# A change to a kernel

A Trainium2 kernel in Tile. Each change is traced through the code before it is run; then its result is given, and at the end why.

## The reference

~~~python
import jax, jax.numpy as jnp
from jax import lax
import numpy as np
D_MODEL = 1024
BATCH = 1
SEQ = 1024
DEPTH = 1
PLE_DIM = 256
POOL_GROUPS = 4
POOL_WIDTH = D_MODEL // 2
POOL_GROUP_DIM = POOL_WIDTH // POOL_GROUPS
POOL_WINDOWS = (2, 4, 8, 16)
MAX_WINDOW = 16
LRU_WIDTH = D_MODEL
LRU_HEADS = 8
LRU_HEAD_DIM = LRU_WIDTH // LRU_HEADS
CONV_WIDTH = 4
LRU_C = 8.0
N_BRANCHES = 2
D_FF = ((8 * D_MODEL // 3 + 255) // 256) * 256
RMS_EPS = 1e-6
IN_COLS = POOL_WIDTH + 2 * LRU_WIDTH + N_BRANCHES * D_MODEL
kernel_name = "hybrid_pool_rglru_gated_block"
def rms_norm(x, g):
    xf = x.astype(jnp.float32)
    return xf * lax.rsqrt(jnp.mean(xf * xf, axis=-1, keepdims=True) + RMS_EPS) * g.astype(jnp.float32)
def causal_multiscale_pool(z, w_grp, scale):
    B, S, _ = z.shape
    zf = z.astype(jnp.float32)
    csum = jnp.cumsum(zf, axis=1)
    csum_pad = jnp.pad(csum, ((0, 0), (MAX_WINDOW, 0), (0, 0)))
    pos = jnp.arange(S)
    outs = []
    for g, w in enumerate(POOL_WINDOWS):
        lo, hi = g * POOL_GROUP_DIM, (g + 1) * POOL_GROUP_DIM
        cur = csum[:, :, lo:hi]
        prev = csum_pad[:, MAX_WINDOW - w:MAX_WINDOW - w + S, lo:hi]
        count = jnp.minimum(pos + 1, w).astype(jnp.float32)[None, :, None]
        outs.append((cur - prev) / count - zf[:, :, lo:hi])
    pooled = jnp.stack(outs, axis=2)
    mixed = jnp.einsum('bsgc,gcd->bsgd', pooled, w_grp.astype(jnp.float32))
    return mixed.reshape(B, S, POOL_WIDTH) * scale.astype(jnp.float32)
def _linear_recurrence_combine(earlier, later):
    a1, b1 = earlier
    a2, b2 = later
    return a1 * a2, a2 * b1 + b2
def rglru_branch(z_x, z_g, conv_w, conv_b, w_rg, b_rg, w_ig, b_ig, lam):
    B, S, _ = z_x.shape
    f32 = jnp.float32
    xc = lax.conv_general_dilated(
        z_x.astype(f32), conv_w.astype(f32)[:, None, :], window_strides=(1,),
        padding=[(CONV_WIDTH - 1, 0)], dimension_numbers=('NWC', 'WIO', 'NWC'),
        feature_group_count=LRU_WIDTH) + conv_b.astype(f32)
    xh = xc.reshape(B, S, LRU_HEADS, LRU_HEAD_DIM)
    r = jax.nn.sigmoid(jnp.einsum('bshi,hij->bshj', xh, w_rg.astype(f32)) + b_rg.astype(f32)).reshape(B, S, LRU_WIDTH)
    ig = jax.nn.sigmoid(jnp.einsum('bshi,hij->bshj', xh, w_ig.astype(f32)) + b_ig.astype(f32)).reshape(B, S, LRU_WIDTH)
    log_a = -LRU_C * r * jax.nn.softplus(-lam.astype(f32))
    a = jnp.exp(log_a)
    mult = jnp.sqrt(jnp.maximum(1.0 - jnp.exp(2.0 * log_a), 0.0))
    mult = jnp.where((jnp.arange(S) == 0)[None, :, None], 1.0, mult)
    b = mult * ig * xc
    _, h = lax.associative_scan(_linear_recurrence_combine, (a, b), axis=1)
    return h * jax.nn.gelu(z_g.astype(f32))
def setup_inputs(seed: int = 0) -> dict:
    key = jax.random.key(seed)
    ks = jax.random.split(key, 32)
    f32 = jnp.float32
    nrm = lambda k, shape, fan_in: jax.random.normal(k, shape, f32) * (fan_in ** -0.5)
    gain = lambda k, shape: 1.0 + 0.02 * jax.random.normal(k, shape, f32)
    small = lambda k, shape: 0.02 * jax.random.normal(k, shape, f32)
    u = jax.random.uniform(ks[14], (DEPTH, LRU_WIDTH), f32, 0.9, 0.999)
    s = u ** (1.0 / LRU_C)
    lru_lambda = jnp.log(s) - jnp.log1p(-s)
    return {
        "x": jax.random.normal(ks[0], (BATCH, SEQ, D_MODEL), f32),
        "p": jax.random.normal(ks[1], (DEPTH, BATCH, SEQ, PLE_DIM), f32),
        "norm1_g": gain(ks[2], (DEPTH, D_MODEL)),
        "w_in": nrm(ks[3], (DEPTH, D_MODEL, IN_COLS), D_MODEL),
        "b_gate": small(ks[4], (DEPTH, N_BRANCHES, D_MODEL)),
        "pool_w": nrm(ks[5], (DEPTH, POOL_GROUPS, POOL_GROUP_DIM, POOL_GROUP_DIM), POOL_GROUP_DIM),
        "pool_scale": 1.0 + 0.1 * jax.random.normal(ks[6], (DEPTH, POOL_WIDTH), f32),
        "pool_proj": nrm(ks[7], (DEPTH, POOL_WIDTH, D_MODEL), POOL_WIDTH),
        "conv_w": nrm(ks[8], (DEPTH, CONV_WIDTH, LRU_WIDTH), CONV_WIDTH),
        "conv_b": small(ks[9], (DEPTH, LRU_WIDTH)),
        "w_rg": nrm(ks[10], (DEPTH, LRU_HEADS, LRU_HEAD_DIM, LRU_HEAD_DIM), LRU_HEAD_DIM),
        "b_rg": small(ks[11], (DEPTH, LRU_HEADS, LRU_HEAD_DIM)),
        "w_ig": nrm(ks[12], (DEPTH, LRU_HEADS, LRU_HEAD_DIM, LRU_HEAD_DIM), LRU_HEAD_DIM),
        "b_ig": small(ks[13], (DEPTH, LRU_HEADS, LRU_HEAD_DIM)),
        "lru_lambda": lru_lambda,
        "lru_proj": nrm(ks[15], (DEPTH, LRU_WIDTH, D_MODEL), LRU_WIDTH),
        "w_out": nrm(ks[16], (DEPTH, D_MODEL, D_MODEL), D_MODEL),
        "norm2_g": gain(ks[17], (DEPTH, D_MODEL)),
        "w_ffn_in": nrm(ks[18], (DEPTH, D_MODEL, 2 * D_FF), D_MODEL),
        "w_ffn_out": nrm(ks[19], (DEPTH, D_FF, D_MODEL), D_FF),
        "ple_norm_g": gain(ks[20], (DEPTH, D_MODEL)),
        "w_ple_gate": nrm(ks[21], (DEPTH, D_MODEL, D_MODEL), D_MODEL),
        "w_ple_proj": nrm(ks[22], (DEPTH, PLE_DIM, D_MODEL), PLE_DIM),
        "final_g": gain(ks[23], (D_MODEL,)),
    }
def reference(x, p, norm1_g, w_in, b_gate, pool_w, pool_scale, pool_proj, conv_w, conv_b,
              w_rg, b_rg, w_ig, b_ig, lru_lambda, lru_proj, w_out, norm2_g, w_ffn_in,
              w_ffn_out, ple_norm_g, w_ple_gate, w_ple_proj, final_g):
    B, S, _ = x.shape
    f32 = jnp.float32
    h = x.astype(f32)
    for i in range(DEPTH):
        u = rms_norm(h, norm1_g[i])
        z = u @ w_in[i].astype(f32)
        z_pool, z_lru, z_gelu, z_gate = jnp.split(
            z, [POOL_WIDTH, POOL_WIDTH + LRU_WIDTH, POOL_WIDTH + 2 * LRU_WIDTH], axis=-1)
        y_pool = causal_multiscale_pool(z_pool, pool_w[i], pool_scale[i]) @ pool_proj[i].astype(f32)
        y_lru = rglru_branch(z_lru, z_gelu, conv_w[i], conv_b[i], w_rg[i], b_rg[i],
                             w_ig[i], b_ig[i], lru_lambda[i]) @ lru_proj[i].astype(f32)
        gates = jax.nn.sigmoid(z_gate.reshape(B, S, N_BRANCHES, D_MODEL) + b_gate[i].astype(f32))
        merged = gates[:, :, 0, :] * y_pool + gates[:, :, 1, :] * y_lru
        h = h + merged @ w_out[i].astype(f32)
        v = rms_norm(h, norm2_g[i])
        g_ff, u_ff = jnp.split(v @ w_ffn_in[i].astype(f32), 2, axis=-1)
        h = h + (jax.nn.silu(g_ff) * u_ff) @ w_ffn_out[i].astype(f32)
        e = p[i].astype(f32) @ w_ple_proj[i].astype(f32)
        ple_gate = jax.nn.sigmoid(rms_norm(h, ple_norm_g[i]) @ w_ple_gate[i].astype(f32))
        h = h + ple_gate * e
    return rms_norm(h, final_g).astype(x.dtype)
_drawn_inputs = setup_inputs
def setup_inputs(seed=0):
    import zlib
    import numpy as np
    out = dict(_drawn_inputs(seed))
    spreads = {}
    factors = {'norm1_g': 5.045,
     'b_gate': 8.0,
     'b_rg': 8.0,
     'b_ig': 8.0,
     'norm2_g': 4.582,
     'ple_norm_g': 8.0,
     'final_g': 2.904}
    for name, (base, spread) in spreads.items():
        noise = np.random.default_rng([zlib.crc32(name.encode()), seed]).standard_normal(out[name].shape)
        drawn = base * np.exp(spread * noise) if base else spread * noise
        out[name] = __import__('jax').numpy.asarray(drawn.astype(out[name].dtype))
    for name, factor in factors.items():
        out[name] = (out[name] * factor).astype(out[name].dtype)
    return out
~~~

## The kernel

This version passes the check below.

~~~python
from collections import deque
from contextlib import ExitStack
import concourse.bass as bass
import concourse.tile as tile
from concourse import mybir
from concourse._compat import with_exitstack
F32 = mybir.dt.float32
BF16 = mybir.dt.bfloat16
F32R = mybir.dt.float32r
AF = mybir.ActivationFunctionType
ALU = mybir.AluOpType
ET = mybir.EngineType
P = 128
D = 1024
T = 1024
H = 512
KD = D // P
DFF = 2816
NJ = DFF // P
PLE = 256
KP = PLE // P
NG = 4
NH = 8
EPS = 1e-6
LRU_C = 8.0
NA = 51
NWARM = 10
NFIRST = 4
NHOLD = 4
CHUNKS = ((0, 3), (3, 7), (7, 11))
AHEAD = 3
LOADS = 2
RATE = 0.5
C_G1, C_BG, C_PS, C_CW, C_CB, C_BR, C_BI, C_LAM, C_G2, C_G3, C_GF = (
    0, 8, 24, 28, 60, 68, 76, 84, 92, 100, 108)
NCONST = 116
PRODUCT = {1: ("A11", "B11", "A"), 2: ("A12", "B21", "B"), 3: ("S4", "B22", "C"),
           4: ("A22", "T4", "A"), 5: ("S1", "T1", "C"), 6: ("S2", "T2", "A"), 7: ("S3", "T3", "A")}
class Unit:
    def __init__(self, wops, emit, post=None, pre=None, us=2.7):
        self.wops, self.emit, self.post, self.pre, self.us = wops, emit, post, pre, us
        self.ahead, self.loads = AHEAD, LOADS
        self.early = None
@with_exitstack
def hybrid_block(ctx: ExitStack, tc: tile.TileContext, xT, pT, vec, w_in, w_rgig, w_pool,
                 w_pproj, w_lru, w_out, w_fin, w_fout, w_pg, w_pp, outT):
    nc = tc.nc
    act, dve, pool, pe = nc.scalar, nc.vector, nc.gpsimd, nc.tensor
    cp = ctx.enter_context(tc.tile_pool(name="cp", bufs=1))
    ap_ = ctx.enter_context(tc.tile_pool(name="ap", bufs=1))
    dp = ctx.enter_context(tc.tile_pool(name="dp", bufs=1, space=bass.MemoryType.DRAM))
    pp = ctx.enter_context(tc.tile_pool(name="pp", bufs=8, space=bass.MemoryType.PSUM))
    ctx.enter_context(tc.manual_schedule(engines={ET.PE, ET.SP, ET.DVE, ET.Activation, ET.Pool}))
    def at(name, dt=F32):
        return ap_.tile([P, T], dt, name=name, tag="a", bufs=NA)
    def ps():
        return pp.tile([P, H], F32, name="ps", tag="ps")
    def spill(name):
        return dp.tile([P, T], F32, name=name, tag=name)
    LOW, HIGH = slice(0, H), slice(H, T)
    def store(out, x):
        pool.dma_start(out, x)
    warm = cp.tile([P, H], BF16, name="warm")
    dve.memset(warm, 1.0)
    wps = ps()
    for _ in range(NWARM):
        pe.matmul(wps, warm[:, :P], warm, start=True, stop=True)
    cv = cp.tile([P, NCONST], F32, name="cv")
    mean = cp.tile([P, 1], F32, name="mean")
    pool.memset(mean, 1.0 / D)
    ident = cp.tile([P, P], F32, name="ident")
    pool.memset(ident, 1.0)
    pool.affine_select(ident, ident, pattern=[[-1, P]], compare_op=ALU.is_equal, fill=0.0, base=0,
                       channel_multiplier=1)
    icnt = cp.tile([P, 16], F32, name="icnt")
    for t in range(16):
        pool.memset(icnt[:, t:t + 1], 1.0 / (t + 1))
    def col(base, i):
        return cv[:, base + i:base + i + 1]
    def hi(op, x):
        act.copy(op[:, :x.shape[1]], x)
    def lo(op, x):
        n = x.shape[1]
        dve.tensor_tensor(op[:, H:H + n], x, op[:, :n].bitcast(F32), ALU.subtract)
    def split(x, name):
        ops = at(name, F32R), at(name, F32R)
        for op, s in zip(ops, (LOW, HIGH)):
            hi(op, x[:, s])
        for op, s in zip(ops, (LOW, HIGH)):
            lo(op, x[:, s])
        return ops
    def split_scaled(x, scale, name):
        ops = at(name, F32R), at(name, F32R)
        for op, s in zip(ops, (LOW, HIGH)):
            act.activation(op[:, :H], x[:, s], AF.Copy, scale=scale)
        for op, s in zip(ops, (LOW, HIGH)):
            dve.scalar_tensor_tensor(op[:, H:], x[:, s], scale, op[:, :H].bitcast(F32), ALU.mult,
                                     ALU.subtract)
        return ops
    class Raw:
        def __init__(self, src):
            self.src, self.tile = src, None
        def load(self):
            if self.tile is None:
                n = self.src.shape[-1]
                self.tile = at("wr")
                nc.sync.dma_start(self.tile[:, :n], self.src)
    class Direct:
        def __init__(self, raw, a, b):
            self.raw, self.a, self.b = raw, a, b
        def load(self):
            self.raw.load()
        def first(self):
            self.x = self.raw.tile[:, self.a:self.b]
            self.op = at("w", F32R)
            hi(self.op, self.x)
        def second(self):
            lo(self.op, self.x)
            del self.x
    class PairOf:
        def __init__(self, src1, src2, shared, j):
            self.r1, self.r2 = Raw(src1), Raw(src2)
            self.shared, self.j = shared, j
            self.n = src1.shape[-1] // 2
        def place(self, name):
            n = self.n
            if name == "S2":
                t = self.shared[self.j // 2]
                return t[:, :n] if self.j % 2 == 0 else t[:, H:H + n]
            r, right = {"A11": (self.r1, 0), "S3": (self.r1, 0), "A12": (self.r1, 1), "S4": (self.r1, 1),
                        "A21": (self.r2, 0), "S1": (self.r2, 0), "A22": (self.r2, 1)}[name]
            return r.tile[:, right * n:(right + 1) * n]
        def operand(self, name):
            if name == "S2" and self.j // 2 not in self.shared:
                self.shared[self.j // 2] = at("s2")
            for f, out, a, b in {"S1": ((dve.tensor_sub, "S3", "A11", "A21"),
                                        (dve.tensor_add, "S1", "A21", "A22")),
                                 "S2": ((dve.tensor_sub, "S2", "A22", "S3"),),
                                 "S4": ((dve.tensor_sub, "S4", "A12", "S2"),)}.get(name, ()):
                f(self.place(out), self.place(a), self.place(b))
            return at("w", F32R), self.place(name)
    class Sum:
        def __init__(self, pair, name):
            self.pair, self.name = pair, name
        def load(self):
            if self.name in ("A11", "A12"):
                self.pair.r1.load()
            else:
                self.pair.r2.load()
        def first(self):
            self.op, self.x = self.pair.operand(self.name)
            hi(self.op, self.x)
        def second(self):
            lo(self.op, self.x)
            del self.x
    def mm3(bank, wop, c, xop, first, last, more=False):
        a, b = wop[:, c * P:(c + 1) * P], wop[:, H + c * P:H + (c + 1) * P]
        pe.matmul(bank, a, xop[:, :H], start=first, stop=False, skip_group_check=more)
        pe.matmul(bank, a, xop[:, H:], start=False, stop=False, skip_group_check=more)
        pe.matmul(bank, b, xop[:, :H], start=False, stop=last, skip_group_check=more)
    def mm6(banks, wop, c, xops, first, last):
        a, b = wop[:, c * P:(c + 1) * P], wop[:, H + c * P:H + (c + 1) * P]
        for w, s, f, e in ((a, LOW, first, False), (a, HIGH, False, False), (b, LOW, False, last)):
            for bank, xop in zip(banks, xops):
                pe.matmul(bank, w, xop[:, s], start=f, stop=e)
    background = deque()
    have = set()
    credit = [0.0]
    def step(g):
        try:
            return next(g)
        except StopIteration:
            background.remove(g)
            return 0.0
    def run_background(us):
        credit[0] = min(credit[0] + us, 3.0)
        waiting = []
        while credit[0] > 0:
            g = next((g for g in list(background)[:2] if g not in waiting), None)
            if g is None:
                return
            cost = step(g)
            if cost is None:
                waiting.append(g)
            else:
                credit[0] -= cost
                if g in background and len(background) > 1 and background[0] is g:
                    background[0], background[1] = background[1], background[0]
    def force(*keys):
        while any(k not in have for k in keys):
            assert background or inserted, keys
            for g in list(background)[:2]:
                step(g)
            while inserted:
                u = inserted.popleft()
                u.emit()
                u.post()
    def finish(g):
        for _ in g:
            pass
    units = []
    inserted = deque()
    def drive():
        wseq, place = [], {}
        for u in units:
            for w in u.wops:
                if id(w) not in place:
                    place[id(w)] = len(wseq)
                    wseq.append(w)
        loaded = made = done = 0
        at_w = -1
        before = None
        def after():
            if before is not None and before.post is not None:
                before.post()
        for u in units:
            while inserted:
                after()
                before = inserted.popleft()
                before.emit()
            after()
            before = u
            if u.early is not None:
                u.early()
            for w in u.wops:
                at_w = max(at_w, place[id(w)])
            last = min(at_w + u.ahead, len(wseq) - 1)
            while loaded < len(wseq) and loaded <= last + 1 + u.loads:
                wseq[loaded].load()
                loaded += 1
            while done < made and done <= last:
                wseq[done].second()
                done += 1
            while made < len(wseq) and made <= last + 1:
                wseq[made].first()
                made += 1
            while done <= at_w:
                wseq[done].second()
                done += 1
            if u.pre is not None:
                u.pre()
            run_background(u.us * RATE)
            u.emit()
        after()
    def add_square(x, ss, first):
        if first:
            act.activation(ss, x, AF.Square)
        else:
            sq = at("sq")
            act.activation(sq, x, AF.Square)
            dve.tensor_add(ss, ss, sq)
    class Rstd:
        def __init__(self, ss, t0=0, t1=T):
            self.ss, self.t0, self.t1, self.n = ss, t0, t1, (t1 - t0) // P
        def sums(self, last=None):
            n = self.n
            m = ps()
            for i in range(n):
                t = self.t0 + i * P
                pe.matmul(m[:, i:i + 1], self.ss[:, t:t + P], mean, start=True, stop=last is None)
                if last is not None:
                    pe.matmul(m[:, i:i + 1], last[:, i * P:(i + 1) * P], mean, start=False, stop=True)
            sm = cp.tile([P, 3, 8], F32, name="sm", tag="sm", bufs=3)
            v, r, t = (sm[:, i, :n] for i in range(3))
            dve.tensor_scalar(v, m[:, :n], EPS, None, ALU.add)
            act.activation(t, v, AF.Sqrt)
            dve.reciprocal(r, t)
            dve.tensor_mul(t, r, r)
            dve.tensor_mul(t, t, v)
            dve.tensor_scalar(t, t, -0.5, 1.5, ALU.mult, ALU.add)
            dve.tensor_mul(r, r, t)
            self.v, self.r = v, r
        def spread(self, r=None, keep=True):
            r = self.r if r is None else r
            rep = at("rstd") if keep else None
            for b in range(0, self.n, 4):
                bank = ps()
                n = min(4, self.n - b)
                for i in range(n):
                    pe.matmul(bank[:, i * P:(i + 1) * P],
                              r[:, b + i:b + i + 1].broadcast_to([P, P]), ident, start=True, stop=True)
                if not keep:
                    return bank
                act.copy(rep[:, self.t0 + b * P:self.t0 + (b + n) * P], bank[:, :n * P])
            return rep
    class Acts:
        def __init__(self, nk=4):
            self.op, self.a, self.b, self.done, self.nk = {}, {}, {}, set(), nk
            self.steps = [(n, k, s) for n in ORDER for k, s in
                          [(0, 0)] + [p for k in range(1, nk) for p in ((k, 0), (k - 1, 1))] + [(nk - 1, 1)]]
        def source(self, name, k):
            t = (self.b if name in ("B21", "B22") else self.a)[k]
            return t[:, HIGH if name in ("B22", "T3") else LOW]
        def run(self, name, k, second):
            if (name, k, second) in self.done:
                return
            self.done.add((name, k, second))
            x = self.source(name, k)
            if second:
                lo(self.op[name, k], x)
                return
            a = self.a[k]
            if name == "T1":
                dve.tensor_sub(x, a[:, HIGH], x)
            elif name == "T2":
                b = self.b[k]
                dve.tensor_sub(x, b[:, HIGH], x)
                dve.tensor_sub(a[:, HIGH], b[:, HIGH], a[:, HIGH])
            elif name == "T4":
                dve.tensor_sub(x, self.b[k][:, LOW], x)
            self.op[name, k] = at("x" + name, F32R)
            hi(self.op[name, k], x)
        def make(self, name, part=1.0):
            mine = [s for s in self.steps if s[0] == name]
            for s in mine[:-int(-len(mine) * part // 1)]:
                self.run(*s)
    ORDER = ("B11", "T1", "T2", "B21", "T3", "B22", "T4")
    QS = (1, 5, 6, 2, 7, 3, 4)
    def strassen(acts, pairs, out_of, pre=None, nk=4, last=None, groups=None):
        ws = []
        banks = {}
        outs = {}
        n = len(pairs)
        groups = groups or [3] + [2] * ((n - 6) // 2) + [3]
        for size in groups:
            shared = {}
            ws += [PairOf(*p, shared, j) for j, p in enumerate(pairs[len(ws):len(ws) + size])]
        def unit(i, q, where, j, size):
            wname, xname, bname = PRODUCT[q]
            w = Sum(ws[i], wname)
            def emit():
                if (i, bname) not in banks:
                    banks[i, bname] = ps()
                bank = banks[i, bname]
                first = q in (1, 2, 5)
                for k in range(nk):
                    mm3(bank, w.op, k, acts.op[xname, k], first and k == 0, k == nk - 1,
                        not first)
            def post():
                if i not in outs:
                    outs[i] = out_of(i)
                outs[i](q, banks[i, bname])
            u = Unit([w], emit, post, us=0.68 * nk)
            if pre is not None and where == 0:
                u.pre = lambda: pre(q, j, size)
            elif last is not None and where == len(groups) - 1:
                u.pre = lambda: last(q, j, size)
            return u
        i = 0
        for where, size in enumerate(groups):
            units.extend(unit(i + j, q, where, j, size) for q in QS for j in range(size))
            i += size
    def some_operands(acts, k, names):
        for name in names:
            if name == "T2":
                acts.run("T1", k, 0)
                acts.run("T1", k, 1)
            acts.run(name, k, 0)
            yield {"T1": 0.7, "T2": 1.4, "T4": 0.7}.get(name, 0.1)
            yield None
            acts.run(name, k, 1)
            yield 0.7
    def prepare(acts):
        def pre(q, j, size):
            at_q = QS.index(q)
            if j == 0:
                acts.make(ORDER[at_q])
            if at_q + 1 < len(ORDER):
                acts.make(ORDER[at_q + 1], part=(j + 1) / size)
        return pre
    class Plain:
        def __init__(self, then1, then2):
            self.then = then1, then2
            self.z, self.left = None, {2, 3}
        def __call__(self, q, bank):
            if self.z is None:
                self.z = at("z"), at("z")
            self.left.discard(q)
            z1, z2 = self.z
            if q == 1:
                act.copy(z1[:, LOW], bank)
            elif q == 2:
                dve.tensor_add(z1[:, LOW], z1[:, LOW], bank)
            elif q == 6:
                act.copy(z1[:, HIGH], bank)
            elif q == 3:
                dve.tensor_add(z1[:, HIGH], z1[:, HIGH], bank)
            elif q == 5:
                act.copy(z2[:, HIGH], bank)
            elif q == 7:
                dve.tensor_add(z2[:, HIGH], z2[:, HIGH], bank)
            else:
                act.copy(z2[:, LOW], bank)
                self.then[1](z2)
            if q in (2, 3) and not self.left:
                self.then[0](z1)
    ps_raw = [at("pr") for _ in range(KP)]
    xk = [at("x") for _ in range(KD)]
    wpp_ops = [Direct(Raw(w_pp[m]), 0, PLE) for m in range(KD)]
    act.dma_start(cv, vec)
    for k in range(KD):
        nc.sync.dma_start(xk[k], xT[k])
    for k in range(KP):
        nc.sync.dma_start(ps_raw[k], pT[k])
        wpp_ops[k].load()
    for k in range(KP, KD):
        wpp_ops[k].load()
    ss1 = at("ss")
    for k in range(KD):
        add_square(xk[k], ss1, k == 0)
    pops = [(at("p", F32R), at("p", F32R)) for _ in ps_raw]
    for k in range(KP):
        for i in (0, 1):
            for f in (hi, lo):
                f(pops[k][i], ps_raw[k][:, (LOW, HIGH)[i]])
        wpp_ops[k].first()
        wpp_ops[k].second()
    for w in wpp_ops[KP:]:
        w.first()
        w.second()
    e_spill = [spill(f"e{m}") for m in range(KD)]
    norm1 = Rstd(ss1)
    state = {}
    def ple_unit(m):
        banks = []
        w = wpp_ops[m]
        def emit():
            if m == 0:
                norm1.sums()
            banks.extend((ps(), ps()))
            for k in range(KP):
                if k == 1 and m == 2:
                    state["rstd1"] = norm1.spread()
                for bank, xop in zip(banks, pops[k]):
                    mm3(bank, w.op, k, xop, k == 0, k == KP - 1)
        def post():
            e = at("e")
            act.copy(e[:, LOW], banks[0])
            act.copy(e[:, HIGH], banks[1])
            store(e_spill[m], e)
        u = Unit([], emit, post)
        if m < 2:
            u.ahead, u.loads = -2, 6
        else:
            u.ahead = min(2 * m - 4, AHEAD)
        return u
    beside = [ple_unit(m) for m in range(NFIRST, KD)]
    for m in range(NFIRST):
        units.append(ple_unit(m))
    xa = Acts()
    def normed(x, g):
        dve.scalar_tensor_tensor(x, x, g, state["rstd1"], ALU.mult, ALU.mult)
    prepare_x = prepare(xa)
    def pre_z(q, j, size):
        if q == 1 and j:
            for k in (2 * j - 2, 2 * j - 1):
                normed(xk[4 + k], col(C_G1, 4 + k))
                xa.b[k] = xk[4 + k]
        prepare_x(q, j, size)
        if q == 4:
            have.add("xa")
    sc = cp.tile([P, 8, NH], F32, name="sc")
    e_, d_, s_, s2, acc, mx, nsp, psp = (sc[:, i, :] for i in range(8))
    def softplus():
        while "xa" not in have:
            yield None
        lam = cv[:, C_LAM:C_LAM + NH]
        act.activation(e_, lam, AF.Abs)
        act.activation(e_, e_, AF.Exp, scale=-1.0)
        pool.tensor_scalar(d_, e_, 2.0, None, ALU.add)
        yield None
        dve.reciprocal(d_, d_)
        pool.tensor_mul(s_, e_, d_)
        pool.tensor_mul(s2, s_, s_)
        pool.tensor_scalar(acc, s2, 1.0 / 17, 1.0 / 15, ALU.mult, ALU.add)
        for q in (13, 11, 9, 7, 5, 3, 1):
            pool.tensor_mul(acc, acc, s2)
            pool.tensor_scalar(acc, acc, 1.0 / q, None, ALU.add)
        pool.tensor_mul(acc, acc, s_)
        pool.tensor_scalar(mx, lam, -1.0, 0.0, ALU.mult, ALU.max)
        pool.tensor_add(acc, acc, acc)
        pool.tensor_add(acc, acc, mx)
        pool.tensor_scalar(nsp, acc, -LRU_C, None, ALU.mult)
        pool.tensor_scalar(psp, acc, LRU_C, None, ALU.mult)
        yield 0.4
    def kept_operands(a, b, out, k, key):
        acts = Acts(1)
        acts.a[0], acts.b[0] = a, b
        for name in ORDER:
            acts.run(name, 0, 0)
            yield {"T1": 0.7, "T2": 1.4, "T4": 0.7}.get(name, 0.1)
            yield None
            acts.run(name, 0, 1)
            store(out[name, k], acts.op.pop((name, 0)).bitcast(F32))
            yield 0.7
        have.add((key, k))
    class Loaded:
        def __init__(self, src, key, k0, n, order, begin, step):
            self.src, self.key, self.k0, self.op = src, key, k0, {}
            self.order, self.begin, self.step, self.units = order, begin, step, 0
        def load_some(self, every=False):
            n = len(self.order) if every else int((self.units - self.begin) / self.step) + 1
            self.units += 1
            for name, k in self.order[len(self.op):max(n, 0)]:
                force((self.key, self.k0 + k))
                self.op[name, k] = at("l" + name, F32R)
                nc.sync.dma_start(self.op[name, k].bitcast(F32), self.src[name, self.k0 + k])
    gl_spill = [spill(f"gl{c}") for c in range(NH)]
    y_spill = [spill(f"y{c}") for c in range(NH)]
    g_spill = [spill(f"g{i}") for i in range(16)]
    m_spill = [spill(f"mx{i}") for i in range(NG)]
    def chain(c, z):
        while "xa" not in have:
            yield None
        if c % 2:
            for _ in range(5):
                yield None
        xc = at("xc")
        act.activation(xc, z, AF.Identity, scale=col(C_CW, 3 * NH + c), bias=col(C_CB, c))
        yield None
        for j in (2, 1, 0):
            d = 3 - j
            dve.scalar_tensor_tensor(xc[:, d:], z[:, :T - d], col(C_CW, j * NH + c), xc[:, d:],
                                     ALU.mult, ALU.add)
            if j == 2:
                wr = at("wrg")[:, :2 * P]
                nc.sync.dma_start(wr, w_rgig[c])
            yield 1.3
        w = at("wrgo", F32R)
        xo = {0: at("xc0", F32R)}
        hi(w, wr)
        hi(xo[0], xc[:, LOW])
        yield None
        lo(w, wr)
        lo(xo[0], xc[:, LOW])
        yield 1.1
        r, ig = at("r"), at("ig")
        def half(h):
            banks = []
            def emit():
                banks.extend((ps(), ps()))
                for i in (0, 1):
                    mm3(banks[i], w, i, xo[h], True, True)
            def post():
                s = (LOW, HIGH)[h]
                act.activation(r[:, s], banks[0], AF.Sigmoid, bias=col(C_BR, c))
                act.activation(ig[:, s], banks[1], AF.Sigmoid, bias=col(C_BI, c))
                have.add(("rg", c, h))
            return Unit([], emit, post)
        yield None
        inserted.append(half(0))
        xo[1] = at("xc1", F32R)
        hi(xo[1], xc[:, HIGH])
        yield None
        lo(xo[1], xc[:, HIGH])
        yield 0.7
        yield None
        inserted.append(half(1))
        while ("rg", c, 1) not in have:
            yield None
        th, q = at("th"), at("q")
        act.activation(th, r, AF.Tanh, scale=psp[:, c:c + 1])
        act.activation(r, r, AF.Exp, scale=nsp[:, c:c + 1])
        act.activation(q, r, AF.Square)
        dve.tensor_mul(ig, ig, xc)
        yield 1.2
        yield None
        dve.scalar_tensor_tensor(th, q, 1.0, th, ALU.add, ALU.mult)
        dve.tensor_scalar(th, th, 0.0, None, ALU.max)
        yield 1.9
        act.activation(th, th, AF.Sqrt)
        pool.memset(th[:, 0:1], 1.0)
        while ("gl", c) not in have:
            yield None
        gl = at("gl")
        nc.sync.dma_start(gl, gl_spill[c])
        yield None
        dve.tensor_mul(ig, ig, th)
        yield 1.2
        dve.tensor_tensor_scan(ig, r, ig, 0.0, ALU.mult, ALU.add)
        yield 2.3
        dve.tensor_mul(ig, ig, gl)
        yield 1.2
        store(y_spill[c], ig)
        have.add(("y", c))
    wpo = {}
    def pooling(gi, z):
        while "xa" not in have:
            yield None
        w = 2 << gi
        cur = z
        for i in range(gi + 1):
            d = 1 << i
            nxt = at("ws")
            pool.tensor_copy(nxt[:, :d], cur[:, :d])
            dve.tensor_add(nxt[:, d:], cur[:, d:], cur[:, :T - d])
            cur = nxt
            yield 1.3
        wr = at("wrp")[:, :P]
        nc.sync.dma_start(wr, w_pool[:, gi * P:(gi + 1) * P])
        dve.tensor_mul(cur[:, :w], cur[:, :w], icnt[:, :w])
        dve.tensor_sub(cur[:, :w], cur[:, :w], z[:, :w])
        dve.scalar_tensor_tensor(cur[:, w:], cur[:, w:], 1.0 / w, z[:, w:], ALU.mult, ALU.subtract)
        yield 1.6
        wo = at("wpo", F32R)
        xo = {0: at("pl0", F32R)}
        hi(wo, wr)
        hi(xo[0], cur[:, LOW])
        yield None
        lo(wo, wr)
        lo(xo[0], cur[:, LOW])
        yield 0.9
        mx_ = at("mx")
        def half(h):
            bank = []
            def emit():
                bank.append(ps())
                mm3(bank[0], wo, 0, xo[h], True, True)
            def post():
                act.activation(mx_[:, (LOW, HIGH)[h]], bank[0], AF.Copy, scale=col(C_PS, gi))
                if h == 1:
                    store(m_spill[gi], mx_)
                    have.add(("mx", gi))
            return Unit([], emit, post)
        yield None
        inserted.append(half(0))
        xo[1] = at("pl1", F32R)
        hi(xo[1], cur[:, HIGH])
        yield None
        lo(xo[1], cur[:, HIGH])
        yield 0.7
        yield None
        inserted.append(half(1))
        yield 0.1
    ZP, ZL, ZG, ZS = 0, 4, 12, 20
    def then(i):
        def lru(z):
            background.append(chain(i - ZL, z))
            if i == ZL + NH - 1:
                background.append(begin_mixed())
        def pool_(z):
            background.append(pooling(i, z))
        def gelu(z):
            act.activation(z, z, AF.Gelu_apprx_tanh)
            store(gl_spill[i - ZG], z)
            have.add(("gl", i - ZG))
        def gate(z):
            act.activation(z, z, AF.Sigmoid, bias=col(C_BG, i - ZS))
            store(g_spill[i - ZS], z)
        return gate if i >= ZS else gelu if i >= ZG else lru if i >= ZL else pool_
    zs = []
    rest = [(ZS + i, ZS + i + 1) for i in range(0, 16, 2)]
    rest[1:1] = [(ZP, ZP + 1)]
    rest[3:3] = [(ZP + 2, ZP + 3)]
    for c in range(0, NH, 2):
        zs += [(ZL + c, ZL + c + 1), (ZG + c, ZG + c + 1)] + rest[:2]
        rest = rest[2:]
    zs += rest
    background.append(softplus())
    def last_z(q, j, size):
        if q == 6:
            have.add("free")
    strassen(xa, [(w_in[a], w_in[b]) for a, b in zs],
             lambda i: Plain(then(zs[i][0]), then(zs[i][1])), pre_z, last=last_z)
    def early():
        for k in range(4):
            normed(xk[k], col(C_G1, k))
            xa.a[k] = xk[k]
            xa.run("B11", k, 0)
            if k:
                xa.run("B11", k - 1, 1)
        xa.run("B11", 3, 1)
    units[NFIRST].early = early
    for i, u in enumerate(beside):
        units.insert(NFIRST + 1 + 2 * i, u)
    def plain(srcs, nk, xs_of, done, pre=None, side=1, order=None):
        order = order or range(nk)
        mine = {}
        for m, src in enumerate(srcs):
            raws = Raw(src)
            banks = {}
            parts = [(a, min(a + 4, nk)) for a in range(0, nk, 4)]
            for a, b in parts:
                w = Direct(raws, a * P, b * P)
                def emit(m=m, w=w, a=a, b=b, banks=banks):
                    if a == 0:
                        banks[m] = ps(), ps()
                    xs = xs_of()
                    for k in order[a:b]:
                        mm6(banks[m], w.op, k % 4, xs[k], k == order[0], k == order[-1])
                def post(m=m, b=b, banks=banks):
                    if b == nk:
                        done(m, banks[m])
                def before(m=m, a=a):
                    if pre is not None:
                        pre(m, a)
                mine[m, a] = Unit([w], emit, post, before, us=1.36 * (b - a))
        seq = [(m, a) for a, b in parts for m in range(side)]
        seq += [(m, a) for m in range(side, len(srcs)) for a, b in parts]
        units.extend(mine[i] for i in seq)
    mixed, ys = {}, {}
    t0 = {}
    gate_of = {}
    def load_gate(i):
        gate_of[i] = at("g")
        nc.sync.dma_start(gate_of[i], g_spill[i])
    def reload(src, into, key, name):
        x = at(name)
        nc.sync.dma_start(x, src)
        yield None
        yield None
        ops = into[key] = at(name, F32R), at(name, F32R)
        hi(ops[0], x[:, LOW])
        hi(ops[1], x[:, HIGH])
        yield None
        lo(ops[0], x[:, LOW])
        lo(ops[1], x[:, HIGH])
        have.add((name, "op", key))
        yield 1.4
    def begin_mixed():
        while "free" not in have or any(("mx", g) not in have for g in range(NG)):
            yield None
        for gi in range(NG):
            background.append(reload(m_spill[gi], mixed, gi, "mx"))
        load_gate(0)
    def pre_pproj(m, a):
        if m == 0:
            force(*[("y", c) for c in range(NH)], *[("mx", "op", g) for g in range(NG)])
            for c in range(NH):
                background.append(reload(y_spill[c], ys, c, "y"))
        if m + 1 < KD:
            load_gate(m + 1)
    def done_pproj(m, banks):
        g = gate_of.pop(m)
        for b, s in zip(banks, (LOW, HIGH)):
            dve.tensor_mul(g[:, s], g[:, s], b)
        t0[m] = g
    plain([w_pproj[m] for m in range(KD)], NG, lambda: mixed, done_pproj, pre_pproj)
    ma = Acts()
    def pre_lru(m, a):
        if m == 0 and a == 0:
            force(*[("y", "op", c) for c in range(4)])
            load_gate(8)
        if m == 0 and a == 4:
            force(*[("y", "op", c) for c in range(4, NH)])
        if a == 0 and m + 1 < KD:
            load_gate(8 + m + 1)
    def done_lru(m, banks):
        g = gate_of.pop(8 + m)
        for b, s in zip(banks, (LOW, HIGH)):
            dve.tensor_mul(g[:, s], g[:, s], b)
        dve.tensor_add(g, g, t0.pop(m))
        if m % 2 == 0:
            ma.a[m // 2] = g
            background.append(some_operands(ma, m // 2, ("B11", "T1")))
        else:
            ma.b[m // 2] = g
            background.append(some_operands(ma, m // 2, ("T2", "B21")))
    plain([w_lru[m] for m in range(KD)], KD, lambda: ys, done_lru, pre_lru, 2)
    h_spill = [spill(f"h{m}") for m in range(KD)]
    va = Acts()
    xr = {}
    def load_xr(m):
        xr[m] = at("xr")
        nc.sync.dma_start(xr[m], xT[m])
    prepare_m = prepare(ma)
    def loads_of_group(m0):
        def pre(q, j, size):
            i = QS.index(q)
            if m0 == 0:
                if i == 0 and j == 0:
                    state["ss2"] = at("ss")
                    state["rep1"] = norm1.spread()
                prepare_m(q, j, size)
            if j == 0 and i in (2, 3, 4, 5):
                load_xr(m0 + {2: 0, 3: 2, 4: 1, 5: 3}[i])
        return pre
    def residual(m):
        def then(z):
            h = xr.pop(m)
            dve.tensor_add(h, h, z)
            store(h_spill[m], h)
            v = at("v")
            dve.scalar_tensor_tensor(v, h, col(C_G2, m), state["rep1"], ALU.mult, ALU.mult)
            if m % 2 == 0:
                va.a[m // 2] = v
                background.append(some_operands(va, m // 2, ("B11", "T1")))
            else:
                va.b[m // 2] = v
                background.append(some_operands(va, m // 2, ("T2",)))
            add_square(h, state["ss2"], m == 0)
            if m == KD - 1:
                state["norm2"] = Rstd(state["ss2"])
        return then
    strassen(ma, [(w_out[2 * i], w_out[2 * i + 1]) for i in range(KD // 2)],
             lambda i: Plain(residual(2 * i), residual(2 * i + 1)), loads_of_group(0),
             last=loads_of_group(4), groups=[2, 2])
    f_spill = [spill(f"f{j}") for j in range(NJ)]
    prepare_v = prepare(va)
    def pre_fin(q, j, size):
        prepare_v(q, j, size)
        if q == 5 and j == 0:
            state["norm2"].sums()
            n2 = state["norm2"]
            ratio = cp.tile([P, 8], F32, name="ratio")
            dve.reciprocal(ratio, norm1.r)
            dve.tensor_mul(ratio, ratio, n2.r)
            state["ratio"] = ratio
        if q == 7 and j == 0:
            state["rep2"] = state["norm2"].spread(state["ratio"])
        if q == 4:
            have.add("va")
    class Gated:
        def __init__(self, j):
            self.j, self.g, self.u, self.left = j, None, None, 7
        def __call__(self, q, bank):
            if self.g is None:
                self.g, self.u = at("fg"), at("fu")
            g, u = self.g, self.u
            if q == 1:
                act.copy(g[:, LOW], bank)
            elif q == 2:
                dve.tensor_add(g[:, LOW], g[:, LOW], bank)
            elif q == 6:
                act.copy(g[:, HIGH], bank)
            elif q == 3:
                dve.tensor_add(g[:, HIGH], g[:, HIGH], bank)
            elif q == 5:
                act.copy(u[:, HIGH], bank)
            elif q == 7:
                dve.tensor_add(u[:, HIGH], u[:, HIGH], bank)
            else:
                dve.tensor_mul(u[:, LOW], bank, state["rep2"][:, LOW])
            self.left -= 1
            if not self.left:
                background.append(self.last())
        def last(self):
            while "va" not in have:
                yield None
            rep, g, u = state["rep2"], self.g, self.u
            dve.tensor_mul(g, g, rep)
            act.activation(g, g, AF.Silu)
            dve.tensor_mul(u[:, HIGH], u[:, HIGH], rep[:, HIGH])
            yield 1.9
            yield None
            dve.tensor_mul(u, u, g)
            f_tile[self.j] = u
            yield 1.2
            if self.j % 2:
                k = self.j // 2
                background.append(kept_operands(f_tile.pop(2 * k), f_tile.pop(2 * k + 1), f_spill, k, "f"))
    f_tile = {}
    f_spill = {(n, k): dp.tile([P, T], F32, name=f"f{n}_{k}", tag=f"f{n}_{k}")
               for n in ORDER for k in range(NJ // 2)}
    hs, v2 = {}, {}
    class Residual:
        def __init__(self, c, i):
            self.c, self.i, self.left = c, i, [4, 3]
            if c == 0:
                for m in (2 * i, 2 * i + 1):
                    hs[m] = at("h")
            elif c == 1:
                self.h = at("hr"), at("hr")
                for m, h in zip((2 * i, 2 * i + 1), self.h):
                    nc.sync.dma_start(h, h_spill[m])
        def __call__(self, q, bank):
            h = hs[2 * self.i], hs[2 * self.i + 1]
            for t, s in {1: ((0, LOW),), 2: ((0, LOW),), 6: ((0, HIGH),), 3: ((0, HIGH),),
                         5: ((1, HIGH),), 7: ((1, HIGH),), 4: ((1, LOW),)}[q]:
                if self.c == 0 and q in (1, 5, 6, 4):
                    act.copy(h[t][:, s], bank)
                else:
                    dve.tensor_add(h[t][:, s], h[t][:, s], bank)
                self.left[t] -= 1
                if not self.left[t] and self.c == 1:
                    dve.tensor_add(h[t], h[t], self.h[t])
                if not self.left[t] and self.c == len(CHUNKS) - 1:
                    complete.append(2 * self.i + t)
                    if "room" in have:
                        some_v2()
    complete = deque()
    def some_v2():
        while complete:
            done_fout(complete.popleft())
    def done_fout(m):
        if "ss3" not in state:
            state["ss3"] = at("ss")
            first = True
        else:
            first = False
        v2[m] = split_scaled(hs[m], col(C_G3, m), "v2")
        add_square(hs[m], state["ss3"], first)
    chunks = [Loaded(f_spill, "f", k0, k1 - k0, [(n, k) for n in ORDER for k in range(k1 - k0)],
                     4 if k0 == 0 else 3, 1.1 if k0 == 0 else 0.8) for k0, k1 in CHUNKS]
    def next_chunk(c):
        def last(q, j, size):
            if c < len(CHUNKS):
                chunks[c].load_some()
                return
            if q == QS[3]:
                have.add("room")
            if "room" in have and complete:
                done_fout(complete.popleft())
        return last
    strassen(va, [(w_fin[j], w_fin[NJ + j]) for j in range(NJ)], Gated, pre_fin,
             last=next_chunk(0))
    for c, (k0, k1) in enumerate(CHUNKS):
        def pre_fout(q, j, size, c=c):
            chunks[c].load_some()
        strassen(chunks[c], [(w_fout[2 * i, :, k0 * 2 * P:k1 * 2 * P],
                              w_fout[2 * i + 1, :, k0 * 2 * P:k1 * 2 * P]) for i in range(KD // 2)],
                 lambda i, c=c: Residual(c, i), pre_fout, k1 - k0, next_chunk(c + 1), [2, 2])
    def run_all():
        while background:
            for g in list(background)[:2]:
                step(g)
    es = {}
    def load_e(m):
        es[m] = at("e")
        nc.sync.dma_start(es[m], e_spill[m])
    def ple_gate(m, s, bank, ss, last=False):
        hm = hs[m][:, s]
        g = state["gp"] = at("pg")
        g = g[:, :H]
        dve.tensor_mul(g, bank, state["rstd3"][:, s])
        act.activation(g, g, AF.Sigmoid)
        some()
        dve.tensor_mul(g, g, es[m][:, s])
        dve.tensor_add(hm, hm, g)
        if m == 0:
            act.activation(ss[:, s], hm, AF.Square)
        else:
            sq = at("sq")[:, :H]
            act.activation(sq, hm, AF.Square)
            some()
            if last:
                return sq
            dve.tensor_add(ss[:, s], ss[:, s], sq)
    def put_out(rstd4, m, s):
        hm = hs[m][:, s]
        dve.scalar_tensor_tensor(hm, hm, col(C_GF, m), rstd4, ALU.mult, ALU.mult)
        nc.sync.dma_start(outT[m, :, s], hm)
    todo = deque()
    def some():
        if todo:
            put_out(*todo.popleft())
    def pre_pg(m, a):
        if m == 0 and a == 0:
            run_all()
            state["ss4"] = at("ss4")
            load_e(0)
            load_e(1)
        elif a == 0 and m + 1 < KD:
            load_e(m + 1)
        if m == 0 and a == 4:
            state["norm3"] = Rstd(state["ss3"])
            state["norm3"].sums()
    def done_pg(m, banks):
        if "rstd3" not in state:
            state["rstd3"] = state["norm3"].spread()
        for b, s in zip(banks, (LOW, HIGH)):
            ple_gate(m, s, b, state["ss4"])
    plain([w_pg[m] for m in range(KD - NHOLD)], KD, lambda: v2, done_pg, pre_pg, 3,
          (0, 1, 2, 3, 4, 6, 5, 7))
    tails = {}
    for m in range(KD - NHOLD, KD):
        r = Raw(w_pg[m])
        tails[m] = Direct(r, 0, H), Direct(r, H, T)
    halves = {}
    for p, s in enumerate((LOW, HIGH)):
        for m in range(KD - NHOLD, KD):
            bank = []
            def emit(p=p, m=m, bank=bank):
                bank.append(ps())
                for k in range(KD):
                    if p == 1 and m == KD - NHOLD and k == 5:
                        halves[0] = Rstd(state["ss4"], 0, H)
                        halves[0].sums()
                    mm3(bank[0], tails[m][k // 4].op, k % 4, v2[k][p], k == 0, k == KD - 1)
                if p == 1 and m == KD - NHOLD:
                    rep = halves[0].spread(keep=False)
                    todo.extend((rep, i, LOW) for i in range(KD))
            def post(p=p, m=m, s=s, bank=bank):
                end = p == 1 and m == KD - 1
                sq = ple_gate(m, s, bank[0], state["ss4"], end)
                if not end:
                    some()
                    return
                while todo:
                    some()
                n4 = Rstd(state["ss4"], H, T)
                n4.sums(sq)
                rep = n4.spread(keep=False)
                for i in range(KD):
                    put_out(rep, i, HIGH)
            def pre(p=p, m=m):
                if p == 0 and m + 1 < KD:
                    load_e(m + 1)
            units.append(Unit(list(tails[m]), emit, post, pre, us=5.4))
    drive()
def kernel(**inputs):
    import numpy as np
    import concourse.bacc as bacc
    from concourse.bass_utils import run_bass_kernel_spmd
    a = {k: np.asarray(v) for k, v in inputs.items()}
    def cols(v):
        return v.reshape(-1, P).T
    def tiles(w):
        k, m = w.shape
        return np.ascontiguousarray(
            w.reshape(k // P, P, m // P, P).transpose(2, 1, 0, 3)).reshape(m // P, P, k)
    vec = np.concatenate([
        cols(a["norm1_g"][0]), cols(a["b_gate"][0].reshape(-1)), cols(a["pool_scale"][0]),
        cols(a["conv_w"][0].reshape(-1)), cols(a["conv_b"][0]), cols(a["b_rg"][0].reshape(-1)),
        cols(a["b_ig"][0].reshape(-1)), cols(a["lru_lambda"][0]), cols(a["norm2_g"][0]),
        cols(a["ple_norm_g"][0]), cols(a["final_g"])], axis=1)
    def pairs(w):
        return w.reshape(KD // 2, 2, P, -1).transpose(1, 0, 2, 3).reshape(D, -1)
    blocks = [2 * k + i for k0, k1 in CHUNKS for i in (0, 1) for k in range(k0, k1)]
    arrays = {
        "xT": a["x"][0].T.reshape(KD, P, T),
        "pT": a["p"][0, 0].T.reshape(KP, P, T),
        "vec": vec,
        "w_in": tiles(a["w_in"][0]),
        "w_rgig": np.concatenate([a["w_rg"][0], a["w_ig"][0]], axis=2),
        "w_pool": a["pool_w"][0].transpose(1, 0, 2).reshape(P, NG * P),
        "w_pproj": tiles(a["pool_proj"][0]),
        "w_lru": tiles(a["lru_proj"][0]),
        "w_out": tiles(pairs(a["w_out"][0])),
        "w_fin": tiles(pairs(a["w_ffn_in"][0])),
        "w_fout": tiles(a["w_ffn_out"][0].reshape(NJ, P, D)[blocks].reshape(DFF, D)),
        "w_pg": tiles(a["w_ple_gate"][0]),
        "w_pp": tiles(a["w_ple_proj"][0]),
    }
    arrays = {k: np.ascontiguousarray(v) for k, v in arrays.items()}
    nc = bacc.Bacc("TRN2", target_bir_lowering=False, num_devices=1)
    args = [nc.dram_tensor(k, v.shape, F32, kind="ExternalInput").ap() for k, v in arrays.items()]
    args.append(nc.dram_tensor("outT", (KD, P, T), F32, kind="ExternalOutput").ap())
    with tile.TileContext(nc) as tc:
        hybrid_block(tc, *args)
    r = run_bass_kernel_spmd(nc, [arrays], core_ids=[0])
    got = np.asarray(r.results[0]["outT"])
    return np.ascontiguousarray(got.reshape(D, T).T).reshape(1, T, D)
~~~

## The check

Each version is built for the chip and then run in the instruction-level simulator with its race detector on. The run must end, and the outputs must be finite and agree with the reference within bounds. A version can fail by a data race, a semaphore race, a deadlock, NaN or inf, wrong values, a read of memory that it has not written, or a refusal by the build. The simulator fills memory that was never written with NaN and refuses most reads of bytes that still belong to an earlier tile. Tile gives a tile its slot at its first write; tiles of one tag take their slots in the order in which the code first writes them, while other ready work may be reordered; a deadlock over slots is found when the kernel is built. The race detector takes semaphore waits and drains, with what follows from them, as order. Queue order serves between TensorE's matmuls and transposes, except in the row-tile case below; on another engine it does not order a compute instruction's write after an earlier compute instruction's read, whatever the distance. It also counts as data races, when nothing orders them, two engines on one PSUM bank and 32-partition quadrant, reads included; two matmuls from different row tiles of one tiling mode into one bank and quadrant; and two Pool instructions in which different Q7 cores both read or both write the same 16 partitions, the cores being counted from each operand's start partition. A wait on an engine's compute instruction covers its earlier compute instructions. Most reads of SBUF or PSUM bytes last written under another tensor's name are refused, padding included.

## Change 1, to the kernel above

~~~diff
--- before.py
+++ after.py
@@ -25,7 +25,7 @@
 LRU_C = 8.0
 NA = 51
 NWARM = 10
-NFIRST = 4
+NFIRST = 3
 NHOLD = 4
 CHUNKS = ((0, 3), (3, 7), (7, 11))
 AHEAD = 3
@@ -429,7 +429,7 @@
                 norm1.sums()
             banks.extend((ps(), ps()))
             for k in range(KP):
-                if k == 1 and m == 2:
+                if k == 1 and m == 1:
                     state["rstd1"] = norm1.spread()
                 for bank, xop in zip(banks, pops[k]):
                     mm3(bank, w.op, k, xop, k == 0, k == KP - 1)
@@ -439,10 +439,10 @@
             act.copy(e[:, HIGH], banks[1])
             store(e_spill[m], e)
         u = Unit([], emit, post)
-        if m < 2:
+        if m < 3:
             u.ahead, u.loads = -2, 6
         else:
-            u.ahead = min(2 * m - 4, AHEAD)
+            u.ahead = min(2 * m - 6, AHEAD)
         return u
     beside = [ple_unit(m) for m in range(NFIRST, KD)]
     for m in range(NFIRST):
@@ -670,10 +670,10 @@
             if k:
                 xa.run("B11", k - 1, 1)
         xa.run("B11", 3, 1)
-    units[NFIRST].early = early
+    beside[0].early = early
     for i, u in enumerate(beside):
-        units.insert(NFIRST + 1 + 2 * i, u)
-    def plain(srcs, nk, xs_of, done, pre=None, side=1, order=None):
+        units.insert(NFIRST + (0, 2, 4, 6, 8)[i], u)
+    def plain(srcs, nk, xs_of, done, pre=None, side=1, order=None, ahead=AHEAD):
         order = order or range(nk)
         mine = {}
         for m, src in enumerate(srcs):
@@ -697,6 +697,8 @@
                 mine[m, a] = Unit([w], emit, post, before, us=1.36 * (b - a))
         seq = [(m, a) for a, b in parts for m in range(side)]
         seq += [(m, a) for m in range(side, len(srcs)) for a, b in parts]
+        for u in mine.values():
+            u.ahead = ahead
         units.extend(mine[i] for i in seq)
     mixed, ys = {}, {}
     t0 = {}
@@ -961,7 +963,7 @@
         for b, s in zip(banks, (LOW, HIGH)):
             ple_gate(m, s, b, state["ss4"])
     plain([w_pg[m] for m in range(KD - NHOLD)], KD, lambda: v2, done_pg, pre_pg, 3,
-          (0, 1, 2, 3, 4, 6, 5, 7))
+          (0, 1, 2, 3, 4, 6, 5, 7), 8)
     tails = {}
     for m in range(KD - NHOLD, KD):
         r = Raw(w_pg[m])
@@ -996,7 +998,9 @@
             def pre(p=p, m=m):
                 if p == 0 and m + 1 < KD:
                     load_e(m + 1)
-            units.append(Unit(list(tails[m]), emit, post, pre, us=5.4))
+            u = Unit(list(tails[m]), emit, post, pre, us=5.4)
+            u.ahead = 8
+            units.append(u)
     drive()
 def kernel(**inputs):
     import numpy as np
~~~

### Trace

1. The diff in order.
 - `NFIRST = 3`: three PLE units, not four, are appended to `units` before the Strassen units.
 - `m == 1`: `norm1.spread()` moves from PLE unit 2 into unit 1 (two `ps` banks, one `rstd` tile).
 - `m < 3` and `2 * m - 6`: the weight look-ahead of the PLE units is shifted by one unit (`wr`, `w`, tag `a`).
 - `beside[0].early = early`: `early` moves from the first Strassen unit to PLE unit 3.
 - `(0, 2, 4, 6, 8)[i]`: new insertion places in `units`.
 - `plain(..., ahead=AHEAD)` sets `u.ahead` on each unit; `w_pg` gets 8.
 - The tail units get `u.ahead = 8`.

2. Unit order. `beside` is PLE 3 to 7, five entries, matching the tuple of five offsets. With Strassen units s0, s1, ..., the insertions at 3, 5, 7, 9, 11 give: PLE0, PLE1, PLE2, PLE3, s0, PLE4, s1, PLE5, s2, PLE6, s3, PLE7, s4. No index is out of range.

3. Is `state["rstd1"]` set before its reader? PLE0's emit calls `norm1.sums()`, which sets `self.r`. PLE1's emit, at `k == 1`, runs `norm1.spread()`. `early` runs at the start of PLE3 and calls `normed`, which reads `state["rstd1"]`. PLE1 has been emitted by then. `pre_z` for q = 1, j > 0 runs later still. This closes.

4. PSUM for that move. `ps` allocations run: `wps`, the sums bank, PLE0's two, PLE1's two, the spread's two: eight. PLE2's two need released slots. `wps` is last accessed by the warm matmuls and the sums bank by the `tensor_scalar` into `v`, both earlier in program order. PLE0's banks are drained by its post, emitted at the start of PLE1's turn. The spread's matmuls write only their own banks, in the middle of PLE1's group, so PLE1's accumulation keeps its written bits. No cycle appears.

5. Weight look-ahead at the start. The first group of `strassen(xa, ...)` has size 3, since 14 pairs give `[3] + [2] * 4 + [3]`. With `QS = (1, 5, ...)`, `wseq[0..2]` are A11 of pairs 0, 1, 2, and `wseq[3..5]` are S1 of pairs 0, 1, 2. PLE units have no `wops`, so `at_w = -1` through PLE3.
 - PLE0, PLE1, PLE2: ahead -2, loads 6, so `last = -3`; loads reach index 4; `made <= -2` makes nothing.
 - PLE3: ahead `min(0, 3) = 0`, so `last = -1`; no second; `made <= 0` runs `first()` on index 0. `made = 1`.
 - s0: `at_w = 0`, ahead 3, `last = 3`; loads reach index 6. The second loop, `done < made and done <= last`, has `made = 1`, so it runs `second()` on index 0 only. The first loop, `made <= last + 1`, then runs `first()` on 1, 2, 3 and 4.

6. Does the burst of four firsts harm anything? The question is whether some `first()` overwrites what a pending `second()` must read. `Sum.first` calls `pair.operand`; for "S1" that runs `dve.tensor_sub` with out "S3", inputs "A11" and "A21". `place("S3")` and `place("A11")` are both `(self.r1, 0)`, the same left 512 columns of the `r1` tile. So S1's first destroys A11 of its pair.
 - Index 3 (S1, pair 0): A11 of pair 0 had `second()` on index 0 just before. Safe.
 - Index 4 (S1, pair 1): A11 of pair 1 is index 1. Its `first()` ran moments earlier, but its `second()` has not run, as `done = 1` here.

7. When does index 1 get its second? After the first loop in s0, `while done <= at_w` needs `done <= 0`, but done is 1, so nothing runs. The next unit is PLE4, with `at_w = 0` and ahead `min(2, 3) = 2`, so `last = 2`; it runs `second()` on 1 and 2. `lo(self.op, self.x)` for index 1 then computes x minus hi, with x the region now holding S3 = A11 - A21. The low half of the operand becomes about -A21 plus a rounding residue, where the residue alone was meant. Index 2 is intact, because `first()` on index 5 has not run.

8. Comparison with the old schedule, to check the counting. There PLE2 had ahead 0 (made 1), PLE3 ahead 2: `last = 1`, second on 0, firsts on 1 and 2. Then s0, with `last = 3`, ran seconds on 1 and 2 before firsts on 3 and 4. That ordered A11's low split before S3; the new schedule drops the intermediate step between PLE3 and s0.

9. Could this be a race instead? The DVE `tensor_sub` into `r1` and the earlier ACT `hi` read and later DVE `lo` read are accesses of one tile, which Tile tracks and orders in traced order. The order is well defined and wrong, so the reads are finite and of written bytes. No NaN comes from it.

10. Size of the error. In `mm3` the operand's low half `b` multiplies `xop[:, :H]`, the high part of B11. Product 1 of pair 1 gains about -A21ᵀ·B11, as large as the product itself. Pair 1 of `zs` is `(ZG, ZG + 1)`, the first 256 columns of `z_gelu`. `Plain` puts q = 1 into `z1[:, LOW]`, and later products accumulate on that bank for the other outputs. `gelu` then spills it and `chain` multiplies it into the recurrence output. A quarter of the channels of that branch are grossly wrong.

11. Could the build stop first on tag `a` (51 slots) with ahead 8? At the first `w_pg` unit: `v2` 16, `hs` 8, `ss3` 1 make 25. Loads reach index 11, six raws; firsts reach index 9, ten `w` tiles: 41. Then `ss4` and two `e` tiles: 44. `rstd3`, `pg` and `sq` come later, after the first raws are spent. The Loaded operands were last read by matmuls emitted earlier. The sum stays under 51. `Direct` operands write no shared place, so the burst of step 6 does no harm here.

12. Weighing. No deadlock, refusal or unwritten read is found; PSUM and unit order close. The overwrite of A11 of pair 1 follows from traced order on every schedule. The forecast is finite but wrong output.

Verdict before the run: it gives wrong values (chance of passing: 4 in 100).

### Result

The version gave wrong values.

~~~text
output 0 (1, 1024, 1024): relative error 4.214e-01 (under 2e-2 is asked for); farthest at (0, 432, 986): -4.946202278137207 for 2.2873001098632812
~~~

## Trying a fix

Steps 6 and 7 found it: S3 overwrites pair 1's A11 before index 1's `second()`, hence the finite relative error 4.214e-01 against 2e-2. A repair must make index 1's `first()` before s0, so that s0's seconds cover it; PLE3's look-ahead of 0 prevents that.

~~~diff
--- before.py
+++ after.py
@@ -443,5 +443,5 @@
             u.ahead, u.loads = -2, 6
         else:
-            u.ahead = min(2 * m - 6, AHEAD)
+            u.ahead = min(2 * m - 5, AHEAD)
         return u
     beside = [ple_unit(m) for m in range(NFIRST, KD)]
~~~

PLE3 now makes indices 0 and 1; s0 runs their seconds, then firsts 2, 3 and 4. Both S3 writes therefore follow the low split of their A11. PLE4, with ahead 3, runs seconds 2 and 3 before s1 makes index 5. One `w` tile is taken a unit earlier, with roughly 30 of 51 slots live. PSUM use is unchanged. A hidden second value fault is the remaining, small risk. Chance of passing: 94 in 100.

The patched version passed the check.

The run confirms that PLE3 at ahead 1 and PLE4 at ahead 3 suffice; it was not made on a chip. The patch cures the fault, giving up only the change's later making of index 1 and, since PLE4 now has ahead 3, its later `second()` of index 3. "A repair must make index 1's `first()` before s0" is false: `drive` could instead run index 1's `second()` between the firsts of s0, ahead of index 4's. As patched, `drive` itself is unchanged and guards no other choice of look-ahead numbers.

## Why change 1 failed

An operand made by `Sum` needs its low split before any later `first()` writes its place. `place` puts S3 on A11, and `drive` runs the look-ahead seconds before its firsts, so they can cover only what an earlier unit made; the loop after the firsts reaches only `at_w`, which is 0 in s0. The old schedule was protected by PLE3 at ahead 2, which made 1 and 2, so s0 split both before making 3 and 4.

The instructions are ordered as written and compute the wrong operand, so a chip would get the wrong values too (not run).

The trace in hindsight. The forecast was right, by the true cause. Steps 5 to 7 decided it.

Step 10 holds: bank "A" keeps product 1 while products 6, 7 and 4 accumulate on it, so all four outputs of the pair are hit, two of the eight `z_gelu` tiles over the whole sequence. Step 5 miscounts in "14 pairs give `[3] + [2] * 4 + [3]`": `zs` holds 18 pairs, which give `[3] + [2] * 6 + [3]`; the first group's size of 3, on which the argument rests, stands. The passing run of the patched version, which keeps the unit order and both aheads of 8, shows no second fault in slots, PSUM order or values.

To carry over. When the look-ahead numbers or the unit order of a software pipeline change, replay the made and done counters through every unit that the change affects, and check that no later operand's in-place `first()` overwrites a source whose `second()` is still pending.
